# A change to a kernel

A Trainium2 kernel in Tile. Each change is traced through the code before it is run; then its result is given, and at the end why.

## The inputs

From the reference program:

~~~python
D_MODEL = 1024
BATCH = 1
SEQ = 1024
DEPTH = 1
N_Q_HEADS = 8
N_KV_HEADS = 2
HEAD_DIM = 64
Q_GROUP = N_Q_HEADS // N_KV_HEADS
ATTN_WIDTH = N_Q_HEADS * HEAD_DIM
KV_WIDTH = N_KV_HEADS * HEAD_DIM
WINDOW = 128
BLOCK = 128
N_BUCKETS = 32
MAX_DISTANCE = 128
NEG_INF = -1e30
SSM_WIDTH = D_MODEL // 2
SSM_GROUP = 16
SSM_GROUPS = SSM_WIDTH // SSM_GROUP
SSM_STATE = 64
DT_MIN = 1e-3
DT_MAX = 1e-1
N_BRANCHES = 2
D_FF = 4 * D_MODEL
IN_WIDTH = ATTN_WIDTH + 2 * KV_WIDTH + SSM_WIDTH + N_BRANCHES * D_MODEL
SPLITS = (ATTN_WIDTH, ATTN_WIDTH + KV_WIDTH, ATTN_WIDTH + 2 * KV_WIDTH,
          ATTN_WIDTH + 2 * KV_WIDTH + SSM_WIDTH, ATTN_WIDTH + 2 * KV_WIDTH + SSM_WIDTH + D_MODEL)
RMS_EPS = 1e-6
kernel_name = "hybrid_swa_sink_s5_gated_block"
_drawn_inputs = setup_inputs
def setup_inputs(seed: int = 0) -> dict:
    key = jax.random.key(seed)
    ks = jax.random.split(key, 24)
    f32 = jnp.float32
    nrm = lambda k, shape, scale: jax.random.normal(k, shape, f32) * scale
    n_idx = jnp.arange(SSM_STATE, dtype=f32)
    return {
        "x": jax.random.normal(ks[0], (BATCH, SEQ, D_MODEL), f32),
        "norm_mix_pre": 1.0 + nrm(ks[1], (DEPTH, D_MODEL), 0.05),
        "norm_mix_post": 1.0 + nrm(ks[2], (DEPTH, D_MODEL), 0.05),
        "norm_mlp_pre": 1.0 + nrm(ks[3], (DEPTH, D_MODEL), 0.05),
        "norm_mlp_post": 1.0 + nrm(ks[4], (DEPTH, D_MODEL), 0.05),
        "w_in": nrm(ks[5], (DEPTH, D_MODEL, IN_WIDTH), D_MODEL ** -0.5),
        "rel_bias": nrm(ks[6], (N_BUCKETS, N_Q_HEADS), 0.5),
        "sinks": nrm(ks[7], (DEPTH, N_Q_HEADS), 0.5),
        "lam_re": -0.5 + nrm(ks[8], (DEPTH, SSM_GROUPS, SSM_STATE), 0.02),
        "lam_im": math.pi * n_idx + nrm(ks[9], (DEPTH, SSM_GROUPS, SSM_STATE), 0.02),
        "log_dt": jax.random.uniform(ks[10], (DEPTH, SSM_GROUPS), f32,
                                     math.log(DT_MIN), math.log(DT_MAX)),
        "b_re": nrm(ks[11], (DEPTH, SSM_GROUPS, SSM_STATE, SSM_GROUP), SSM_GROUP ** -0.5),
        "b_im": nrm(ks[12], (DEPTH, SSM_GROUPS, SSM_STATE, SSM_GROUP), SSM_GROUP ** -0.5),
        "c_re": nrm(ks[13], (DEPTH, SSM_GROUPS, SSM_GROUP, SSM_STATE), SSM_STATE ** -0.5),
        "c_im": nrm(ks[14], (DEPTH, SSM_GROUPS, SSM_GROUP, SSM_STATE), SSM_STATE ** -0.5),
        "d_skip": nrm(ks[15], (DEPTH, SSM_WIDTH), 1.0),
        "w_glu": nrm(ks[16], (DEPTH, SSM_WIDTH, SSM_WIDTH), SSM_WIDTH ** -0.5),
        "w_attn_branch": nrm(ks[17], (DEPTH, ATTN_WIDTH, D_MODEL), ATTN_WIDTH ** -0.5),
        "w_ssm_branch": nrm(ks[18], (DEPTH, SSM_WIDTH, D_MODEL), SSM_WIDTH ** -0.5),
        "w_out": nrm(ks[19], (DEPTH, D_MODEL, D_MODEL), D_MODEL ** -0.5),
        "w_ff_in": nrm(ks[20], (DEPTH, D_MODEL, D_FF), D_MODEL ** -0.5),
        "w_ff_out": nrm(ks[21], (DEPTH, D_FF, D_MODEL), D_FF ** -0.5),
    }
def setup_inputs(seed=0):
    import zlib
    import numpy as np
    out = dict(_drawn_inputs(seed))
    spreads = {}
    factors = {'sinks': 23.348, 'lam_re': 64.0, 'b_re': 2.729, 'b_im': 2.8, 'c_re': 2.741, 'c_im': 2.772}
    for name, (base, spread) in spreads.items():
        noise = np.random.default_rng([zlib.crc32(name.encode()), seed]).standard_normal(out[name].shape)
        drawn = base * np.exp(spread * noise) if base else spread * noise
        out[name] = __import__('jax').numpy.asarray(drawn.astype(out[name].dtype))
    for name, factor in factors.items():
        out[name] = (out[name] * factor).astype(out[name].dtype)
    return out
~~~

## The kernel

This version passes the check below. Parts that the changes do not touch are left out, as marked.

~~~python
# ... lines 1 to 3 stand in the diff
from concourse import mybir
from concourse.masks import make_identity
F32 = mybir.dt.float32
F32R = mybir.dt.float32r
I32 = mybir.dt.int32
BF16 = mybir.dt.bfloat16
AF = mybir.ActivationFunctionType
ALU = mybir.AluOpType
D = 1024
L = 1024
P = 128
NH, NKV, DH, G = 8, 2, 64, 4
NBK = 32
SW = 512
EPS = 1e-6
C_Q, C_K, C_U, C_GA, C_GS = 0, 512, 768, 1280, 2304
NC = 16
# ... lines 21 to 23 left out
class Recorder:
    def __init__(self, ops, eng):
        self.ops, self.eng = ops, eng
    def __getattr__(self, name):
        return lambda *a, **k: self.ops.append(lambda: getattr(self.eng, name)(*a, **k))
class WeightQueue:
    RAW, HL = 2, 3
    def __init__(self, blk, raws):
        self.blk = blk
# ... lines 33 to 59 stand in the diff
        self.live -= n
class Block:
    def __init__(self, ctx, tc, I, out):
        self.tc, self.nc, self.I, self.out = tc, tc.nc, I, out
        pool = lambda name, bufs, **kw: ctx.enter_context(tc.tile_pool(name=name, bufs=bufs, **kw))
        self.const = pool("const", 1)
        self.b16 = pool("b16", 6)
        self.r8 = pool("r8", 6)
        self.r4 = pool("r4", 2)
        self.t2 = pool("t2", 5)
        self.rawp = pool("raw", 2)
# ... lines 71 to 74 left out
        self.side = []
        self.lo_eng = None
        self.fine = False
        self.wq = WeightQueue(self, self.weights())
    def big(self, shape, dt=F32R):
        return self.b16.tile([P] + shape, dt, tag="b16", name="b16")
    def r(self, shape, dt=F32):
        return self.r8.tile([P] + shape, dt, tag="r8", name="r8")
    def t(self, shape, dt=F32):
        return self.t2.tile([P] + shape, dt, tag="t2", name="t2")
    def small(self, n, name):
        return self.sm.tile([P, n], F32, tag=name, name=name)
    def q(self, shape, dt=F32):
        return self.r4.tile([P] + shape, dt, tag="r4", name="r4")
    def ps(self):
        return self.psp.tile([P, 512], F32, tag="ps", name="ps")
    def split_w(self, src, shape, big=False):
        nc = self.nc
        if big:
            hi, lo = self.big(shape), self.big(shape)
        else:
# ... lines 96 to 103 stand in the diff
            nc.scalar.activation(out=hi, in_=src, func=AF.Copy)
            (eng or nc.vector).tensor_tensor(out=lo, in0=src, in1=hi.bitcast(F32), op=ALU.subtract)
        else:
            nc.scalar.activation(out=hi, in_=src, func=AF.Copy, scale=scale)
            nc.vector.scalar_tensor_tensor(out=lo, in0=src, scalar=scale, in1=hi.bitcast(F32),
                                           op0=ALU.mult, op1=ALU.subtract)
    def mm3(self, ps, terms, first=True, last=True):
        n = len(terms)
        for i, ((ah, al), (bh, bl)) in enumerate(terms):
            self.nc.tensor.matmul(ps, lhsT=ah, rhs=bh, start=first and i == 0, stop=False)
            self.nc.tensor.matmul(ps, lhsT=ah, rhs=bl, start=False, stop=False)
            self.nc.tensor.matmul(ps, lhsT=al, rhs=bh, start=False, stop=last and i == n - 1)
    def tick(self, n=1):
        while n and self.side:
            try:
                next(self.side[0])
                n -= 1
            except StopIteration:
                self.side.pop(0)
    def micro(self, n=2):
        if self.fine:
            self.tick(n)
    def drain(self):
        while self.side:
            self.tick()
    def weights(self):
        I = self.I
# ... lines 131 to 133 left out
        def rows(k, c):
            return lambda raw: raw[:, 0:k * c].rearrange("p (k c) -> p k c", k=k)
        def cols(w, c0, k=8):
            v = rows(k, 256)
            src = w[:, c0:c0 + 256].rearrange("(k p) c -> p k c", p=P)
            half = lambda i: (lambda raw: v(raw)[:, :, i * P:(i + 1) * P])
            if k == 8:
                return [(v, src)], [(half(0), [8, P]), (half(1), [8, P])]
            return [(v, src)], [(v, [k, 256])]
        for gp in range(2):
            vq = lambda raw: raw.rearrange("p (k a g d) -> p k a g d", k=8, a=2, g=2)
            parts = []
            for a in range(2):
                c0 = C_Q + a * 256 + gp * P
                parts.append(((lambda a: lambda raw: vq(raw)[:, :, a].rearrange("p k g d -> p k (g d)"))(a),
                              wi[:, c0:c0 + P].rearrange("(k p) c -> p k c", p=P)))
            pc = [((lambda g: lambda raw: vq(raw)[:, :, :, g])(g), [8, 2, DH]) for g in range(2)]
            out.append((parts, pc))
        out.append(cols(wi, C_K))
        for cp in range(2):
            out.append(cols(wi, C_U + cp * 256))
        for dp in range(4):
            va = rows(G, 256)
            parts = [((lambda a: lambda raw: va(raw)[a * DH:(a + 1) * DH])(a),
                      wab[a * 256:(a + 1) * 256, dp * 256:(dp + 1) * 256].rearrange("(g p) c -> p g c", p=DH)) for a in range(2)]
            out.append((parts, [(va, [G, 256])]))
            out.append(cols(wi, C_GA + dp * 256))
# ... lines 161 to 169 left out
        def full_rows(w, c):
            v = rows(2, D)
            pc = [((lambda j: lambda raw: rows(2, D)(raw)[:, j])(j), [D]) for j in range(2)]
            return [(v, w[c * 256:(c + 1) * 256].rearrange("(k p) c -> p k c", p=P))], pc
        for _ in W_OUT_PASSES:
            for k in range(4):
                out.append(full_rows(wo, k))
        ff1 = lambda c: cols(f1, c * 256)
        ff2 = lambda c: full_rows(f2, c)
        out.append(ff1(0))
        for c in range(NC - 1):
            out.append(ff1(c + 1))
            out.append(ff2(c))
        out.append(ff2(NC - 1))
        return out
    def consts(self):
# ... lines 186 to 188 left out
        warm = self.small(1, "warm")
        nc.vector.memset(warm, 1.0)
        nc.scalar.activation(out=warm, in_=warm, func=AF.Sqrt)
    def stats(self, src):
        nc = self.nc
        ss, ms, s0 = (self.small(1, n) for n in ("ss", "ms", "s0"))
        junk = self.t([D], BF16)
        nc.scalar.activation(out=junk, in_=src, func=AF.Square, accum_out=ss)
        nc.vector.tensor_scalar(out=ms, in0=ss, scalar1=1.0 / D, scalar2=EPS, op0=ALU.mult, op1=ALU.add)
        nc.scalar.activation(out=s0, in_=ms, func=AF.Sqrt)
        return ms, s0
    def rstd(self, st):
        nc = self.nc
        ms, s0 = st
        r0, e, r1 = (self.small(1, n) for n in ("r0", "e", "r1"))
        nc.vector.reciprocal(out=r0, in_=s0)
        self.micro()
        nc.vector.scalar_tensor_tensor(out=e, in0=r0, scalar=ms, in1=r0, op0=ALU.mult, op1=ALU.mult)
        self.micro()
        nc.vector.tensor_scalar(out=e, in0=e, scalar1=-0.5, scalar2=1.5, op0=ALU.mult, op1=ALU.add)
        self.micro()
        nc.vector.tensor_tensor(out=r1, in0=r0, in1=e, op=ALU.mult)
        self.micro()
        return r1
    def to_T(self, src, hi, lo, o):
        for b in range(2):
            ps = self.ps()
            for k in range(4):
                self.nc.tensor.transpose(ps[:, k * P:(k + 1) * P], src[:, (4 * b + k) * P:(4 * b + k + 1) * P], self.ident)
            v = ps.rearrange("p (k t) -> p k t", k=4)
            self.split(v, hi[:, 4 * b:4 * b + 4, o:o + P], lo[:, 4 * b:4 * b + 4, o:o + P])
            self.micro(4)
    def pre_norm(self):
        nc, I = self.nc, self.I
        x = I["x"][0]
        xs = []
        for pr in range(4):
            xt = self.r([2, D])
            src = x[pr * 256:(pr + 1) * 256].rearrange("(a p) d -> p a d", p=P)
            if pr == 0:
                nc.sync.dma_start(out=xt[:, 0, :], in_=src[:, 0, :])
# ... lines 230 to 239 stand in the diff
        st = [self.stats(tiles[0]), self.stats(tiles[1])]
        def scale(t):
            r = self.rstd(st[t])
# ... lines 243 to 255 stand in the diff
        for ps in gen:
            pass
        return ps
    def proj_halves(self, piece, h, x=None):
        ps = self.ps()
        wh, wl = piece
        if len(wh.shape) == 4:
            wh, wl = (w.rearrange("p k a d -> p k (a d)") for w in piece)
        xh, xl = (x or self.hT)[h]
        for kk in range(2):
            self.mm3(ps, [((wh[:, k, :], wl[:, k, :]), (xh[:, k, :], xl[:, k, :])) for k in range(4 * kk, 4 * kk + 4)],
                     kk == 0, kk == 1)
            yield ps
    def q_evac(self, ps, g, h):
        qh, ql = self.qa
        sl = slice(4 * h, 4 * h + 4)
        self.split(ps.rearrange("p (n t) -> p n t", n=4), qh[:, sl, g, :], ql[:, sl, g, :], scale=DH ** -0.5)
    def k_evac(self, ps, h):
        sl = slice(512 * h, 512 * h + 512)
        self.split(ps, self.kT[:, 0, sl], self.kT[:, 1, sl])
    def v_evac(self, vt, h):
        nc = self.nc
        pt = self.ps()
        for b in range(4):
            nc.tensor.transpose(pt[:, b * P:(b + 1) * P], vt[:, b * P:(b + 1) * P], self.ident)
# ... lines 281 to 313 stand in the diff
            ps = self.proj(piece, h)
            if h:
# ... lines 316 to 322 stand in the diff
            ps = self.proj(piece, h)
            if h:
# ... lines 325 to 331 stand in the diff
            vt.append(self.t([512]))
            ps = self.proj(piece, h)
            if h:
# ... lines 335 to 341 stand in the diff
            self.v_evac(vt[h], h)
        next(bias, None)
    def small_loads(self):
        nc, I, c = self.nc, self.I, self.const
        dma = nc.sync.dma_start
        A, B = self.r([2048]), self.r([2048])
        self.tabA, self.tabB = A, B
        rl = self.t([3 * P + 2])[0:16]
        self.rows = rl[:, 0:3 * P].rearrange("q (c p) -> q c p", c=3)
        self.ldt = rl[:, 3 * P:3 * P + 2]
        dma(out=self.rows[:, 0, :], in_=I["lam_re"][0].rearrange("(q a) p -> q (a p)", a=2))
        dma(out=self.rows[:, 1, :], in_=I["lam_im"][0].rearrange("(q a) p -> q (a p)", a=2))
        dma(out=self.ldt, in_=I["log_dt"].rearrange("o (q a) -> (o q) a", a=2))
        self.BC = B[:, 288:800].rearrange("p (c q e) -> p c q e", c=2, q=16)
        for c_, nm in ((0, "b_re"), (1, "b_im")):
            for a in range(2):
                dma(out=self.BC[a * DH:(a + 1) * DH, c_], in_=I[nm][0].rearrange("(q a) p c -> a p q c", a=2)[a])
        self.csrc = self.t([2, 4, DH])
        for c_, nm in ((0, "c_re"), (1, "c_im")):
            dma(out=self.csrc[:, c_], in_=I[nm][0].rearrange("(k g) d p -> (g d) k p", k=4))
        self.dsk = c.tile([P, 4], F32, name="dsk")
        dma(out=self.dsk, in_=I["d_skip"].rearrange("o (k p) -> p (o k)", p=P))
        ro = self.t([P + NH])[0:NBK]
        self.oh, self.rb = ro[:, 0:P], ro[:, P:P + NH]
        dma(out=self.rb, in_=I["rel_bias"])
        dma(out=self.oh, in_=I["onehot"])
        self.sink = c.tile([P, NH], F32, name="sink")
        dma(out=self.sink, in_=I["sinks"].to_broadcast([P, NH]))
    def bias_setup(self):
        nc = self.nc
        yield
        ps = self.ps()
        nc.tensor.matmul(ps[0:NH, 0:P], lhsT=self.rb, rhs=self.oh, start=True, stop=True)
        vec = self.t([3, P])[0:NH]
        nc.vector.memset(vec, -1e30)
        nc.vector.tensor_copy(vec[:, 1, :], ps[0:NH, 0:P])
        self.nsink = self.const.tile([P, NH], F32, name="nsink")
        nc.vector.tensor_scalar(out=self.nsink, in0=self.sink, scalar1=-1.0, scalar2=None, op0=ALU.mult)
        yield
        w = 3 * P - 1
        vd = self.dram.tile([NH, P, w], F32, name="vecd")
        vec = vec.rearrange("h a j -> h (a j)")[:, 0:w]
        nc.sync.dma_start(out=vd, in_=vec.unsqueeze(1).to_broadcast([NH, P, w]))
        yield
        self.bias = self.r([NH, 256])
        nc.sync.dma_start(
            out=self.bias,
            in_=bass.AP(vd.tensor, vd.offset + P - 1, [[w - 1, P], [P * w, NH], [1, 256]]),
        )
    def a_scores(self, n, kv, st):
# ... lines 392 to 394 left out
        S, mx = st["S"], st["mx"]
        pr = slice(kv * DH, kv * DH + DH)
        for gp in range(2):
            ps = self.ps().rearrange("p (g s) -> p g s", g=2)
            for gi in range(2):
                g = gp * 2 + gi
                h = kv * G + g
                self.mm3(ps[:, gi, 0:kk], [((qh[pr, n, g, :], ql[pr, n, g, :]),
                                            (self.kT[pr, 0, k0:k0 + kk], self.kT[pr, 1, k0:k0 + kk]))])
            for gi in range(2):
                h = kv * G + gp * 2 + gi
                nc.vector.tensor_tensor_reduce(
                    out=S[:, h, 0:kk], in0=ps[:, gi, 0:kk], in1=self.bias[:, h, b0:256],
                    op0=ALU.add, op1=ALU.max, scale=1.0, scalar=-3.0e38, accum_out=mx[:, h:h + 1])
    def a_softmax(self, n, kv, st):
        nc = self.nc
        kk = 256 if n else P
        S = st["S"]
        hs = slice(kv * G, kv * G + G)
        nm, rs, es, rd = (self.small(G, a) for a in ("nm", "rs", "es", "rd"))
        nc.vector.scalar_tensor_tensor(out=nm, in0=st["mx"][:, hs], scalar=-1.0, in1=self.nsink[:, hs], op0=ALU.mult, op1=ALU.min)
        nc.vector.tensor_tensor(out=es, in0=self.sink[:, hs], in1=nm, op=ALU.add)
        for g in range(G):
            h = kv * G + g
            nc.scalar.activation(out=S[:, h, 0:kk], in_=S[:, h, 0:kk], func=AF.Exp,
                                 bias=nm[:, g:g + 1], accum_out=rs[:, g:g + 1])
        nc.scalar.activation(out=es, in_=es, func=AF.Exp)
        nc.vector.tensor_tensor(out=rs, in0=rs, in1=es, op=ALU.add)
# ... lines 423 to 425 left out
    def a_trans(self, n, kv, st):
        for c in range(2 if n else 1):
            PT = self.q([2, 512], F32R)
            st["PT", kv, c] = PT
            ps = self.ps()
            for g in range(G):
                self.nc.tensor.transpose(ps[:, g * P:(g + 1) * P], st["S"][:, kv * G + g, c * P:(c + 1) * P], self.ident)
            self.split(ps, PT[:, 0, :], PT[:, 1, :])
    def a_pv(self, n, kv, st):
        qh, ql = self.qa
        nch = 2 if n else 1
        po = self.ps()
        kb = n - nch + 1
        PT = [st["PT", kv, c] for c in range(nch)]
        self.mm3(po, [((self.v[:, 0, kb + c, :], self.v[:, 1, kb + c, :]),
                       (PT[c][:, 0, :], PT[c][:, 1, :])) for c in range(nch)])
        pr = slice(kv * DH, kv * DH + DH)
# ... lines 443 to 448 stand in the diff
            if n < 8:
                st = {"S": self.r([NH, 256]), "mx": self.small(NH, "mx")}
                self.a_scores(n, 0, st)
            if prev:
# ... lines 453 to 459 stand in the diff
                self.a_pv(n - 1, 0, prev)
# ... lines 461 to 472 stand in the diff
        if o_re is not None:
            tt(out=o_re, in0=ar, in1=br, op=ALU.mult)
            tt(out=tmp[0], in0=ai, in1=bi, op=ALU.mult)
        if o_im is not None:
            tt(out=o_im, in0=ar, in1=bi, op=ALU.mult)
            tt(out=tmp[1], in0=ai, in1=br, op=ALU.mult)
        if o_re is not None:
            tt(out=o_re, in0=o_re, in1=tmp[0], op=ALU.subtract)
        if o_im is not None:
            tt(out=o_im, in0=o_im, in1=tmp[1], op=ALU.add)
    def dexp(self, v, x, new):
# ... lines 484 to 486 left out
        v.tensor_scalar(out=n, in0=x, scalar1=1.4426950408889634, scalar2=12582912.0, op0=ALU.mult, op1=ALU.add)
        v.tensor_scalar(out=n, in0=n, scalar1=-12582912.0, scalar2=None, op0=ALU.add)
        v.scalar_tensor_tensor(out=r, in0=n, scalar=-0.693359375, in1=x, op0=ALU.mult, op1=ALU.add)
        v.scalar_tensor_tensor(out=r, in0=n, scalar=2.12194440e-4, in1=r, op0=ALU.mult, op1=ALU.add)
        v.tensor_scalar(out=p, in0=r, scalar1=1.0 / 5040, scalar2=None, op0=ALU.mult)
        for k in (720, 120, 24, 6, 2):
            v.scalar_tensor_tensor(out=p, in0=p, scalar=1.0 / k, in1=r, op0=ALU.add, op1=ALU.mult)
        v.scalar_tensor_tensor(out=p, in0=p, scalar=1.0, in1=r, op0=ALU.add, op1=ALU.mult)
        v.tensor_scalar(out=p, in0=p, scalar1=1.0, scalar2=None, op0=ALU.add)
        v.tensor_scalar(out=ni, in0=n, scalar1=127.0, scalar2=8388608.0, op0=ALU.add, op1=ALU.mult)
        v.tensor_tensor(out=p, in0=p, in1=ni.bitcast(F32), op=ALU.mult)
        return p
    def ssm_tables(self):
# ... lines 500 to 502 left out
        def play():
            for op in ops:
                op()
                yield
            ops.clear()
        yield
        A, B = self.tabA, self.tabB
        at = [0]
# ... lines 511 to 514 left out
        PW = B[:, 0:288].rearrange("p (c t q) -> p c t q", c=2, t=9)
# ... lines 516 to 519 left out
        ps = self.ps()
# ... lines 521 to 525 left out
        yield
# ... lines 527 to 553 left out
        pr, pi = PW[:, 0], PW[:, 1]
# ... lines 555 to 674 left out
    def u_proj(self):
        nc = self.nc
        self.ud = self.dram.tile([SW, 8, P], F32, name="ud")
        for cp in range(2):
            ut = self.r([2, 8, P])
            for ci in range(2):
                piece = self.wq.get()
                for h in range(2):
                    for i, ps in enumerate(self.proj_halves(piece, h)):
                        if i == 1:
                            if h:
                                self.wq.done()
                                self.wq.pump()
                            nc.scalar.activation(out=ut[:, ci, :, 64 * h:64 * h + 64], in_=ps.rearrange("p (k j) -> p j k", j=8), func=AF.Copy)
                            if h:
                                c0 = cp * 256 + ci * P
                                nc.sync.dma_start(out=self.ud[c0:c0 + P], in_=ut[:, ci])
                        yield
    def ssm(self):
# ... lines 694 to 721 left out
        def macc(hf, dst, src, i, n):
# ... lines 723 to 730 left out
            v.tensor_tensor(out=dst, in0=dst, in1=t1, op=ALU.add)
        def scan(hf):
            Fv = F[hf].rearrange("p c q (a b) -> p c q a b", b=8)
            for b in range(1, 8):
                macc(hf, Fv[:, :, :, :, b], Fv[:, :, :, :, b - 1], 0, 16)
                yield
            for j, i in ((1, 7), (2, 8), (4, 9), (8, 10)):
                macc(hf, Fv[:, :, :, j:16, 7], Fv[:, :, :, 0:16 - j, 7], i, 16 - j)
                yield
            for b in range(7):
                macc(hf, Fv[:, :, :, 1:16, b], Fv[:, :, :, 0:15, 7], b, 15)
                yield
        def outputs(hf):
            for gb in range(4):
# ... lines 745 to 747 left out
                for gi in range(4):
                    gg = gb // 2 * 8 + gb % 2 + 2 * gi
                    rr = slice(gb % 2 * DH, gb % 2 * DH + DH)
# ... lines 751 to 755 left out
                nc.scalar.activation(out=y2, in_=ps, func=AF.Square)
                v.tensor_scalar(out=y2, in0=y2, scalar1=0.044715, scalar2=1.0, op0=ALU.mult, op1=ALU.add)
                v.tensor_tensor(out=w, in0=y2, in1=ps, op=ALU.mult)
                yield
                nc.scalar.activation(out=w, in_=w, func=AF.Tanh, scale=GELU_C)
                g4 = lambda a: a.rearrange("p (g k) -> p g k", g=4)
                v.scalar_tensor_tensor(out=zt[:, gb % 2:8:2, :], in0=g4(w), scalar=1.0, in1=g4(ps), op0=ALU.add, op1=ALU.mult)
                yield
# ... lines 764 to 770 left out
        yield
        for hf in range(2):
            inputs(hf)
            yield
        load2(0)
        yield from scan(0)
        yield from outputs(0)
        load2(1)
        yield from scan(1)
        yield from outputs(1)
        yield
    def stage1(self):
        nc = self.nc
        self.md = self.dram.tile([D, L], F32, name="md")
        qh, ql = self.qa
        for dp in range(4):
            ab = self.wq.get()
            for di in range(2):
# ... lines 789 to 800 stand in the diff
                                   (qh[:, 4 * h:4 * h + 4, g, :], ql[:, 4 * h:4 * h + 4, g, :])) for g in range(G)])
                    if (di, h) == (1, 1):
                        self.wq.done()
# ... lines 804 to 811 stand in the diff
        zh = [self.r([2, L], F32R) for _ in range(2)]
        zl = [self.r([2, L], F32R) for _ in range(2)]
        for c in range(2):
            nc.sync.dma_start(out=zf[c], in_=self.zd[c * 256:(c + 1) * 256].rearrange("(k p) i c -> p k (i c)", p=P))
        yield
        for h in range(2):
            sl = slice(512 * h, 512 * h + 512)
            for c in range(2):
                self.split(zf[c][:, :, sl], zh[c][:, :, sl], zl[c][:, :, sl])
        yield
        self.zz = (self.big([4, L]), self.big([4, L]))
        for mp in range(2):
            wh, wl = self.wq.get()
            for mi in range(2):
                m = mp * 2 + mi
                cs = slice(mi * P, mi * P + P)
                for h in range(2):
                    sl = slice(512 * h, 512 * h + 512)
                    ps = self.ps()
                    self.mm3(ps, [((wh[:, k, cs], wl[:, k, cs]), (zh[k // 2][:, k % 2, sl], zl[k // 2][:, k % 2, sl]))
                                  for k in range(4)])
                    if (mi, h) == (1, 1):
                        self.wq.done()
                        self.wq.pump()
# ... lines 836 to 838 left out
                    hi, lo = (z[:, m].rearrange("p (k i) -> p i k", i=8)[:, 4 * h:4 * h + 4, :] for z in self.zz)
                    self.split(sg.rearrange("p (i k) -> p i k", i=4), hi, lo)
    def stage2(self):
        nc = self.nc
        zh, zl = self.zz
        mf = [self.r([2, L]) for _ in range(2)]
        sg4 = [self.r([2, L]) for _ in range(2)]
        def gate(piece, h, sg):
            nc.scalar.activation(out=sg, in_=self.proj(piece, h), func=AF.Sigmoid)
        def merge(sb, d, h, sg, out):
            cs = slice(d % 2 * P, d % 2 * P + P)
            sl = slice(512 * h, 512 * h + 512)
# ... lines 851 to 853 left out
            self.mm3(ps, [((sb[0][:, k, cs], sb[1][:, k, cs]), (zh[:, k, sl], zl[:, k, sl])) for k in range(4)])
            nc.vector.tensor_tensor(out=sg, in0=sg, in1=ps, op=ALU.mult)
            nc.vector.tensor_tensor(out=out, in0=sg, in1=ma, op=ALU.add)
        for dp in range(2):
            sb = self.wq.get()
            for di in range(2):
                piece = self.wq.get()
                for h in range(2):
                    sg = self.t([512])
                    gate(piece, h, sg)
                    if h:
                        self.wq.done()
                    merge(sb, dp * 2 + di, h, sg, mf[dp][:, di, 512 * h:512 * h + 512])
                    self.wq.pump()
            self.wq.done()
        for dp in range(2):
            for di in range(2):
                piece = self.wq.get()
                for h in range(2):
                    gate(piece, h, sg4[dp][:, di, 512 * h:512 * h + 512])
                self.wq.done()
                self.wq.pump()
        self.mT = [(self.big([8, 512]), self.big([8, 512])) for _ in range(2)]
        sb = [self.wq.get() for _ in range(2)]
        for h in range(2):
            sl = slice(512 * h, 512 * h + 512)
            hi, lo = self.mT[h]
            for dp in range(2):
                for di in range(2):
                    d = 4 + dp * 2 + di
                    m = self.t([512])
                    merge(sb[dp], d, h, sg4[dp][:, di, sl], m)
                    self.split(mf[dp][:, di, sl], hi[:, dp * 2 + di, :], lo[:, dp * 2 + di, :], eng=nc.gpsimd)
                    self.split(m, hi[:, d, :], lo[:, d, :])
        self.wq.done(2)
        self.wq.pump()
    def mix_norm(self, jobs, last):
        nc = self.nc
        x = self.I["x"][0]
        xx, s1, s2 = {}, {}, {}
# ... lines 894 to 899 stand in the diff
                    xp = self.r([2, D])
# ... lines 901 to 924 stand in the diff
        self.g1, self.g2 = self.q([D]), self.q([D])
        nc.sync.dma_start(out=self.g1, in_=I["norm_mix_post"].to_broadcast([P, D]))
        nc.sync.dma_start(out=self.g2, in_=I["norm_mlp_pre"].to_broadcast([P, D]))
        self.x1d = self.dram.tile([L, D], F32, name="x1d")
        self.h2 = [(self.big([8, 512]), self.big([8, 512]))]
        for tiles in W_OUT_PASSES:
            acc = [[self.ps() for _ in range(2)] for _ in tiles]
            for k in range(8):
                wh, wl = self.wq.get()
                for t, ac in zip(tiles, acc):
                    mh, ml = self.mT[t // 4]
                    ts = slice(t % 4 * P, t % 4 * P + P)
                    a, b = mh[:, k, ts], ml[:, k, ts]
                    for c in range(2):
                        cs = slice(512 * c, 512 * c + 512)
                        nc.tensor.matmul(ac[c], lhsT=a, rhs=wh[:, cs], start=k == 0, stop=False)
                        nc.tensor.matmul(ac[c], lhsT=a, rhs=wl[:, cs], start=False, stop=False)
                        nc.tensor.matmul(ac[c], lhsT=b, rhs=wh[:, cs], start=False, stop=k == 7)
                self.wq.done()
                self.wq.pump()
                self.tick()
            jobs = []
            for i, t in enumerate(tiles):
                if i % 2 == 0:
                    op = self.r([2, D])
                o = op[:, i % 2, :]
                for c in range(2):
                    nc.scalar.activation(out=o[:, c * 512:(c + 1) * 512], in_=acc[i][c], func=AF.Copy)
                jobs.append((t, o))
            if tiles[-1] >= 4 and len(self.h2) == 1:
                self.drain()
                self.h2.append((self.big([8, 512]), self.big([8, 512])))
            self.side.append(self.mix_norm(jobs, tiles[-1] == 7))
            self.tick()
    def mlp(self):
        nc, I = self.nc, self.I
        acc = None
        hid = {}
        def ff1_group(piece, c, m, h):
            ps = self.proj(piece, h, self.h2)
# ... lines 965 to 967 left out
            sl = slice(h * 512, h * 512 + 512)
# ... lines 969 to 971 left out
        def ff1(c):
            new_hid(c)
            for m in range(2):
                piece = self.wq.get()
                for h in range(2):
                    ff1_group(piece, c, m, h)
                self.wq.done()
                self.wq.pump()
        def ff2(cs, ws, t, n):
            ts = slice(t * P, t * P + P)
            ns = slice(n * 512, n * 512 + 512)
            ps = self.ps()
            self.mm3(ps, [((hid[c][0][:, k, ts], hid[c][1][:, k, ts]), (ws[c][k][0][:, ns], ws[c][k][1][:, ns]))
                          for c in cs for k in range(2)])
# ... lines 986 to 988 left out
        for i in range(3):
# ... lines 990 to 992 left out
            first.append(self.wq.get())
            ff1_group(first[i], c, m, 0)
            self.tick(2)
        self.drain()
        for i in range(3):
            c, m = divmod(i, 2)
            ff1_group(first[i], c, m, 1)
            self.wq.done()
            self.wq.pump()
        piece = self.wq.get()
        for h in range(2):
            ff1_group(piece, 1, 1, h)
        self.wq.done()
        self.wq.pump()
        for c in range(NC - 2):
            if c:
                ff1(c + 1)
            ws = {c: [self.wq.get() for _ in range(2)]}
            if acc is None:
                acc = [self.big([4, D], F32) for _ in range(2)]
            for t in range(8):
                for n in range(2):
                    ps = ff2([c], ws, t, n)
                    a = acc[t // 4][:, t % 4, n * 512:(n + 1) * 512]
                    if c == 0:
                        nc.scalar.activation(out=a, in_=ps, func=AF.Copy)
                    else:
                        nc.vector.tensor_tensor(out=a, in0=a, in1=ps, op=ALU.add)
            self.wq.done(2)
            self.wq.pump()
            del hid[c]
        ff1(NC - 1)
        self.mlp_tail(acc, ff2)
    def mlp_tail(self, acc, ff2):
        nc, I = self.nc, self.I
        cs = [NC - 2, NC - 1]
        g = self.q([D])
        nc.sync.dma_start(out=g, in_=I["norm_mlp_post"].to_broadcast([P, D]))
        ws = {c: [self.wq.get(c == NC - 1 and k == 1) for k in range(2)] for c in cs}
        x1 = []
# ... lines 1033 to 1072 stand in the diff
                pass
            self.stage2()
            self.mix_out()
            self.mlp()
def bucket_onehot():
    import numpy as np
    d = np.arange(P)
    half = NBK // 2
    large = half + (np.log(np.maximum(d, 1).astype(np.float32) / half) / math.log(128 / half) * (NBK - half)).astype(np.int32)
# ... lines 1082 to 1088 left out
def kernel(**inputs):
    import numpy as _np
    import concourse.bacc as _bacc
    import concourse.tile as _tile
    from concourse.bass_utils import run_bass_kernel_spmd as _run
    nc = _bacc.Bacc("TRN2", target_bir_lowering=False, num_devices=1)
    arrays, I = {}, {}
    for name in _INS + ["onehot"]:
        a = bucket_onehot() if name == "onehot" else _np.ascontiguousarray(inputs[name])
        arrays[f"in_{name}_dram"] = a
        I[name] = nc.dram_tensor(f"in_{name}_dram", a.shape, mybir.dt.from_np(a.dtype), kind="ExternalInput").ap()
    out = nc.dram_tensor("out_0_dram", (1, L, D), F32, kind="ExternalOutput").ap()
# ... lines 1101 to 1105 left out
~~~

## The check

Each version is built for the chip and then run in the instruction-level simulator with its race detector on. The run must end, and the outputs must be finite and agree with the reference within bounds. A version can fail by a data race, a semaphore race, a deadlock, NaN or inf, wrong values, a read of memory that it has not written, or a refusal by the build. The simulator fills memory that was never written with NaN and refuses most reads of bytes that still belong to an earlier tile. Tile gives a tile its slot at its first write; tiles of one tag take their slots in the order in which the code first writes them, while other ready work may be reordered; a deadlock over slots is found when the kernel is built.

## Change 1, to the kernel above

~~~diff
--- before.py
+++ after.py
@@ -1,3 +1,4 @@
+import itertools
 import math
 from contextlib import ExitStack
 import concourse.bass as bass
@@ -33,27 +34,41 @@
         self.raws = raws
         self.loaded = []
         self.n_load = 0
+        self.in_use = 0
         self.ready = []
+        self.pending = []
         self.live = 0
-    def load(self):
-        while len(self.loaded) < self.RAW and self.n_load < len(self.raws):
+    def load(self, n=RAW):
+        while self.in_use < n and self.n_load < len(self.raws):
             parts, pieces = self.raws[self.n_load]
             raw = self.blk.rawp.tile([P, 2048], F32, tag="raw", name="raw")
             for view, src in parts:
                 self.blk.nc.sync.dma_start(out=view(raw), in_=src)
             self.loaded.append((raw, list(pieces)))
             self.n_load += 1
+            self.in_use += 1
     def pump(self, force=False):
+        self.flush()
         while self.loaded and (self.live + len(self.ready) < self.HL or force):
             raw, pieces = self.loaded[0]
             view, shape = pieces.pop(0)
-            if not pieces:
+            last = not pieces
+            if last:
                 self.loaded.pop(0)
             big = not pieces and not self.loaded
-            self.ready.append(self.blk.split_w(view(raw), shape, big))
-            self.load()
+            piece, lo = self.blk.split_w(view(raw), shape, big)
+            self.ready.append(piece)
+            self.pending.append((lo, last))
+    def flush(self):
+        for lo, last in self.pending:
+            lo()
+            self.in_use -= last
+        self.pending = []
+        self.load()
     def get(self, force=False):
-        self.pump(force)
+        if force or not self.ready:
+            self.pump(force)
+        self.flush()
         self.live += 1
         return self.ready.pop(0)
     def done(self, n=1):
@@ -96,8 +111,8 @@
             hi = self.hlp.tile([P] + shape, F32R, tag="hi", name="hi")
             lo = self.hlp.tile([P] + shape, F32R, tag="lo", name="lo")
         nc.scalar.activation(out=hi, in_=src, func=AF.Copy)
-        (self.lo_eng or nc.vector).tensor_tensor(out=lo, in0=src, in1=hi.bitcast(F32), op=ALU.subtract)
-        return hi, lo
+        eng = self.lo_eng or nc.vector
+        return (hi, lo), lambda: eng.tensor_tensor(out=lo, in0=src, in1=hi.bitcast(F32), op=ALU.subtract)
     def split(self, src, hi, lo, scale=None, eng=None):
         nc = self.nc
         if scale is None:
@@ -230,10 +245,13 @@
                 g = self.q([D])
                 nc.sync.dma_start(out=g, in_=I["norm_mix_pre"].to_broadcast([P, D]))
                 nc.sync.dma_start(out=xt[:, 1, :], in_=src[:, 1, :])
+                self.wq.load(1)
             else:
                 nc.sync.dma_start(out=xt, in_=src)
             if pr == 1:
                 self.wq.load()
+            if pr == 2:
+                self.small_loads()
             xs.append(xt)
         self.hT = [(self.big([8, 512]), self.big([8, 512])) for _ in range(2)]
         tiles = [xs[t // 2][:, t % 2, :] for t in range(8)]
@@ -243,13 +261,13 @@
             nc.vector.scalar_tensor_tensor(out=tiles[t], in0=tiles[t], scalar=r, in1=g, op0=ALU.mult, op1=ALU.mult)
         scale(0)
         for tt in range(8):
-            if tt + 2 < 8:
-                st.append(self.stats(tiles[tt + 2]))
+            if tt == 0:
+                self.wq.pump()
             if tt + 1 < 8:
                 scale(tt + 1)
             self.to_T(tiles[tt], *self.hT[tt // 4], (tt % 4) * P)
-            if tt == 2:
-                self.wq.pump()
+            if tt + 2 < 8:
+                st.append(self.stats(tiles[tt + 2]))
             yield tt
     def proj(self, piece, h, x=None):
         gen = self.proj_halves(piece, h, x)
@@ -281,33 +299,40 @@
         pv = pt.rearrange("p (b c) -> p b c", b=4)
         self.split(pv, self.v[:, 0, 4 * h:4 * h + 4, :], self.v[:, 1, 4 * h:4 * h + 4, :])
     def qkv(self):
+        self.lo_eng = self.nc.gpsimd
         norm = self.pre_norm()
-        for tt in norm:
-            if tt == 0:
-                self.small_loads()
-                tables = self.ssm_tables()
-                bias = self.bias_setup()
-                next(tables)
-                next(bias)
-            if tt == 3:
-                break
-        self.side.append(tables)
+        next(norm)
+        next(norm)
+        self.lo_eng = None
         self.qa = (self.big([8, G, P]), self.big([8, G, P]))
         pieces = [self.wq.get() for _ in range(3)]
-        self.fine = True
-        for g in range(3):
-            self.q_evac(self.proj(pieces[g], 0), g, 0)
-            next(norm, None)
-        for _ in norm:
-            pass
+        tables = self.ssm_tables()
+        bias = self.bias_setup()
+        ps = {}
+        for qt in range(4):
+            h = qt // 2
+            if qt == 2:
+                for gen in (tables, bias):
+                    next(gen)
+                self.side.append(tables)
+                self.fine = True
+            for g in range(3):
+                if qt % 2 == 0:
+                    ps[g] = self.ps()
+                wh, wl = (w.rearrange("p k a d -> p k (a d)") for w in pieces[g])
+                ts = slice(qt % 2 * 256, qt % 2 * 256 + 256)
+                xh, xl = self.hT[h]
+                self.mm3(ps[g][:, ts], [((wh[:, k, :], wl[:, k, :]), (xh[:, k, ts], xl[:, k, ts])) for k in range(8)])
+                if g < 2:
+                    next(norm, None)
+                if qt % 2:
+                    self.q_evac(ps[g], g, h)
+                    if h:
+                        self.wq.done()
+                        self.wq.pump()
         self.fine = False
         next(bias)
-        for g in range(3):
-            ps = self.proj(pieces[g], 1)
-            self.wq.done()
-            self.wq.pump()
-            self.q_evac(ps, g, 1)
-            self.tick(14)
+        self.tick(20)
         next(bias)
         piece = self.wq.get()
         for h in range(2):
@@ -316,7 +341,7 @@
                 self.wq.done()
                 self.wq.pump()
             self.q_evac(ps, 3, h)
-            self.tick(14)
+            self.tick(20)
         self.kT = self.r([2, L], F32R)
         piece = self.wq.get()
         for h in range(2):
@@ -325,7 +350,7 @@
                 self.wq.done()
                 self.wq.pump()
             self.k_evac(ps, h)
-            self.tick(14)
+            self.tick(20)
         piece = self.wq.get()
         vt = []
         for h in range(2):
@@ -335,7 +360,7 @@
                 self.wq.done()
                 self.wq.pump()
             self.nc.scalar.activation(out=vt[h], in_=ps, func=AF.Copy)
-            self.tick(14)
+            self.tick(20)
         self.drain()
         self.v = self.r([2, 8, P], F32R)
         for h in range(2):
@@ -443,6 +468,9 @@
         pv = po.rearrange("p (g t) -> p g t", g=G)
         self.split(pv[pr], qh[pr, n, :, :], ql[pr, n, :, :])
     def attention(self, filler):
+        def fill(n):
+            for _ in range(n):
+                next(filler, None)
         prev = None
         for n in range(9):
             st = {}
@@ -453,7 +481,7 @@
                 self.a_trans(n - 1, 0, prev)
             if n < 8:
                 self.a_softmax(n, 0, st)
-            next(filler, None)
+            fill(1)
             if n < 8:
                 self.a_scores(n, 1, st)
             if prev:
@@ -461,12 +489,10 @@
                 self.a_trans(n - 1, 1, prev)
             if n < 8:
                 self.a_softmax(n, 1, st)
-            next(filler, None)
+            fill(1 if n else 2)
             if prev:
                 self.a_pv(n - 1, 1, prev)
             prev = st
-        for _ in filler:
-            pass
     def cmul(self, eng, o_re, o_im, a, b, tmp):
         tt = eng.tensor_tensor
         (ar, ai), (br, bi) = a, b
@@ -789,12 +815,12 @@
                 d = dp * 2 + di
                 piece = self.wq.get()
                 for h in range(2):
-                    ps = self.proj(piece, h)
+                    for ps in self.proj_halves(piece, h):
+                        yield False
                     if h:
                         self.wq.done()
                     sg = self.t([512])
                     nc.scalar.activation(out=sg, in_=ps, func=AF.Sigmoid)
-                    self.tick(self.rate)
                     pa = self.ps()
                     cs = slice(di * P, di * P + P)
                     self.mm3(pa, [((ab[0][:, g, cs], ab[1][:, g, cs]),
@@ -804,8 +830,7 @@
                     self.wq.pump()
                     nc.vector.tensor_tensor(out=sg, in0=sg, in1=pa, op=ALU.mult)
                     nc.sync.dma_start(out=self.md[d * P:(d + 1) * P, 512 * h:512 * h + 512], in_=sg)
-                    self.tick(self.rate)
-                    yield
+                    yield True
     def glu(self):
         nc = self.nc
         zf = [self.r([2, L]) for _ in range(2)]
@@ -894,6 +919,27 @@
         n = len(jobs)
         add = nc.vector if last else nc.gpsimd
         for i in range(n + 4):
+            if 0 <= i - 4 < n:
+                j = i - 4
+                t, o = jobs[j]
+                self.to_T(o, *self.h2[t // 4], t % 4 * P)
+            if 0 <= i - 3 < n:
+                j = i - 3
+                t, o = jobs[j]
+                r = self.rstd(s2[j])
+                nc.vector.tensor_scalar(out=o, in0=o, scalar1=r, scalar2=None, op0=ALU.mult)
+            if 0 <= i - 2 < n:
+                j = i - 2
+                t, o = jobs[j]
+                s2[j] = self.stats(xx[j])
+                nc.gpsimd.tensor_tensor(out=o, in0=xx[j], in1=self.g2, op=ALU.mult)
+                nc.sync.dma_start(out=self.x1d[t * P:t * P + P], in_=xx[j])
+            if 0 <= i - 1 < n:
+                j = i - 1
+                t, o = jobs[j]
+                r = self.rstd(s1[j])
+                nc.vector.scalar_tensor_tensor(out=o, in0=o, scalar=r, in1=self.g1, op0=ALU.mult, op1=ALU.mult)
+                add.tensor_tensor(out=xx[j], in0=xx[j], in1=o, op=ALU.add)
             if i < n:
                 t, o = jobs[i]
                 if i % 2 == 0:
@@ -901,24 +947,6 @@
                 xx[i] = xp[:, i % 2, :]
                 nc.sync.dma_start(out=xx[i], in_=x[t * P:t * P + P])
                 s1[i] = self.stats(o)
-            if 0 <= i - 1 < n:
-                j = i - 1
-                t, o = jobs[j]
-                r = self.rstd(s1[j])
-                nc.vector.scalar_tensor_tensor(out=o, in0=o, scalar=r, in1=self.g1, op0=ALU.mult, op1=ALU.mult)
-                add.tensor_tensor(out=xx[j], in0=xx[j], in1=o, op=ALU.add)
-                s2[j] = self.stats(xx[j])
-                nc.gpsimd.tensor_tensor(out=o, in0=xx[j], in1=self.g2, op=ALU.mult)
-            if 0 <= i - 2 < n:
-                j = i - 2
-                t, o = jobs[j]
-                nc.sync.dma_start(out=self.x1d[t * P:t * P + P], in_=xx[j])
-                r = self.rstd(s2[j])
-                nc.vector.tensor_scalar(out=o, in0=o, scalar1=r, scalar2=None, op0=ALU.mult)
-            if 0 <= i - 4 < n:
-                j = i - 4
-                t, o = jobs[j]
-                self.to_T(o, *self.h2[t // 4], t % 4 * P)
             yield
     def mix_out(self):
         nc, I = self.nc, self.I
@@ -1033,40 +1061,49 @@
         for q in range(2):
             x1.append(self.big([4, D], F32))
             nc.sync.dma_start(out=x1[q], in_=self.x1d[q * 512:(q + 1) * 512].rearrange("(a p) d -> p a d", p=P))
-        def finish(t, st):
-            a = acc[t // 4][:, t % 4, :]
-            r = self.rstd(st)
-            xx = x1[t // 4][:, t % 4, :]
-            nc.vector.scalar_tensor_tensor(out=a, in0=a, scalar=r, in1=g, op0=ALU.mult, op1=ALU.mult)
-            nc.vector.tensor_tensor(out=xx, in0=xx, in1=a, op=ALU.add)
-            nc.sync.dma_start(out=self.out[0, t * P:(t + 1) * P, :], in_=xx)
+        def finish(t, ss):
+            a, xx = acc[t // 4][:, t % 4, :], x1[t // 4][:, t % 4, :]
+            ms, s0 = self.small(1, "ms"), self.small(1, "s0")
+            nc.vector.tensor_tensor(out=ms, in0=ss[:, 0:1], in1=ss[:, 1:2], op=ALU.add)
+            nc.vector.tensor_scalar(out=ms, in0=ms, scalar1=1.0 / D, scalar2=EPS, op0=ALU.mult, op1=ALU.add)
+            nc.scalar.activation(out=s0, in_=ms, func=AF.Sqrt)
+            r = self.rstd((ms, s0))
+            for cs in ((slice(0, 512), slice(512, D)) if t == 7 else (slice(0, D),)):
+                nc.vector.scalar_tensor_tensor(out=a[:, cs], in0=a[:, cs], scalar=r, in1=g[:, cs], op0=ALU.mult, op1=ALU.mult)
+                nc.vector.tensor_tensor(out=xx[:, cs], in0=xx[:, cs], in1=a[:, cs], op=ALU.add)
+                nc.sync.dma_start(out=self.out[0, t * P:(t + 1) * P, cs], in_=xx[:, cs])
         prev = None
         for t in range(8):
             a = acc[t // 4][:, t % 4, :]
+            ss = self.small(2, "ss2")
             for n in range(2):
                 ps = ff2(cs, ws, t, n)
+                if prev and n == 0:
+                    finish(*prev)
                 an = a[:, n * 512:(n + 1) * 512]
                 nc.vector.tensor_tensor(out=an, in0=an, in1=ps, op=ALU.add)
-            st = self.stats(a)
-            if prev:
-                finish(*prev)
-            prev = (t, st)
+                junk = self.t([512], BF16)
+                nc.scalar.activation(out=junk, in_=an, func=AF.Square, accum_out=ss[:, n:n + 1])
+            prev = (t, ss)
         finish(*prev)
     def run(self):
         with self.tc.manual_schedule():
             self.consts()
             self.qkv()
-            self.attention(self.u_proj())
+            s1 = self.stage1()
+            self.attention(itertools.chain(self.u_proj(), s1))
             self.lo_eng = self.nc.gpsimd
             self.side.append(self.ssm())
             self.tick()
-            self.rate = 3
-            for i, _ in enumerate(self.stage1()):
-                if i == 13:
+            groups = 0
+            for whole in s1:
+                self.tick(2)
+                groups += whole
+                if groups == 13 and whole:
                     self.drain()
                     glu = self.glu()
                     next(glu)
-                if i == 14:
+                if groups == 14 and whole:
                     next(glu)
             self.lo_eng = None
             for _ in glu:
~~~

### Trace

1. Hunks in diff order.
   - `WeightQueue`: `in_use` counts raw slots. The `lo` subtraction is deferred into `pending`. `load` now runs in `flush`, no longer inside the `pump` loop. This touches tags `raw`, `hi`, `lo` and `b16`.
   - `split_w` returns a pair and a closure.
   - `pre_norm`: `load(1)`, earlier `small_loads`, pump at tile 0, stats after the transposes.
   - `qkv`: q projected in quarters of 256 columns, three PSUM tiles held, `tick(20)`.
   - `attention`: 19 fills, no final exhaustion.
   - `stage1`: yields False twice, then True.
   - `mix_norm`: stages reordered.
   - `mlp_tail`: sum of squares in halves in `ss2`.
   - `run`: `itertools.chain`, group counting.

2. Queue at the start. `load(1)` and then `load()` give `loaded` = [raw0, raw1] with `in_use` 2. Each has two q pieces. The first `pump` has `live + len(ready)` = 0, so it splits raw0 p0, raw0 p1 (last, raw1 still loaded) and raw1 p0. None is `big`. Three `get` calls find `ready` non-empty. The first one's `flush` emits three `lo` instructions, drops `in_use` to 1, and loads raw2. The raw tile's slot is asked for only after its last reader is emitted, so two slots suffice. `eng` is captured at split time, so resetting `lo_eng` does not alter these three. They read SBUF only, legal on GpSimd.

3. Quarter projections. Does each read written columns? Two `next(norm)` calls write tiles 0 and 1, which is qt 0. The `next` calls for g 0 and 1 produce tiles 2,3 before qt 1, 4,5 before qt 2 and 6,7 before qt 3. Each quarter is covered. The second quarter's start=True clears the bank's bits, not its data (the Trainium skill, PSUM page). The first quarter's group of 24 matmuls is over and its columns are not accumulated again, so both column halves keep their values. `q_evac` comes after both.

4. `bias` gets four `next` calls: at qt 2, after `fine = False`, after `tick(20)`, and at the end with a default. Those match its three yields and the end. `tables` gets its first `next` at qt 2 and then joins `side`. `small_loads` at pr 2 supplies `tabA` and `rb` beforehand. The r8 tag then holds four x tiles and B, 5 of 6, since A takes its slot only at its first write.

5. `attention`: fills are 1+2 at n = 0, then 2 for each of n = 1..8, so 19. `u_proj` yields 2·2·2·2 = 16 times. Three reach `s1`: False, False, True. The fill at n = 8 that completes group (0, 0, h=0) reads q blocks 0..3, whose `a_pv` is long emitted. `run` keeps its own reference to `s1`, so iteration continues. `groups` counts 15 remaining groups and hits 13 and 14 once each with `whole`, so `glu` is started.

6. Now the `big` flag: `big = not pieces and not self.loaded`. The old loop reloaded after every split, so one popped raw always left another until the list ended. The new loop does not reload. Question: can one pump empty `loaded` midway? After `flush`, `pending` is empty and `loaded` holds exactly two raws. With a and b pieces left in them and k = 3 − live − ready splits, `big` arises midway when k reaches a + b. For k = 1 it cannot, since a + b is at least 2.

7. Where is k = 2? In `stage1` at (di, h) = (1, 1), `done()` for the gate piece and `done()` for `ab` precede a single `pump`. Before those calls, pieces split = pieces finished + 3.
   - dp 0: the pump at di 0 splits the next `ab`. Loaded is then [next gate raw (2), following `ab` (1)]. k = 2 takes both gate pieces, and the `ab` raw remains, so nothing is big.
   - dp 1 and dp 2: for dp 1 the same. For dp 2 the next group is dp 3, and the second raw is the first `glu` raw. Again one raw remains.
   - dp 3: the pump at di 0 takes the first `glu` piece. The following pieces in `get` order are the second `glu` piece and then stage2's first `sb`.

8. Piece shapes there: the raws for `w_glu` and `w_ssm_branch` are in left-out lines. The printed `cols` returns a single piece `(v, [k, 256])` for k other than 8. `glu` and `merge` index k in 0..3 with 256 columns, which is that form. After the flush at di 1, h 0, `loaded` = [glu1 (1 piece), sb0 (1 piece)]. Were both glu pieces one raw, a would still be 1 and b 1. With k = 2 the second split pops sb0, `pieces` is empty and `loaded` is empty. So `big` is True, and sb0 is built with `self.big(shape), self.big(shape)`.

9. b16 has 6 slots. At that moment `hT` holds 4 and `qa` 2. The last `pa` matmuls reading `qa` are emitted before this pump, so `qa` can be released. sb0's `hi` takes one of its slots in this pump. Its `lo` is written at the next flush, the first `get` of `glu`, and takes the other.

10. Next, `glu` creates `self.zz = (self.big([4, L]), self.big([4, L]))` and writes it after its first `get`, so after both sb0 tiles. Who could release two slots?
    - `hT` is still read by `gate` through `self.proj` in the first two `dp` loops of `stage2`.
    - sb0 is read by `merge(sb, ...)` in stage2's first dp, whose `mm3` also reads `zh, zl = self.zz`.

    Thus zz's first write waits for a release of sb0 or `hT`. sb0's release waits on a matmul that needs zz. The last `hT` reads follow those merges on the in-order tensor queue, and the `hi`/`lo` weight slots behind them also wait on `done`. The cycle closes regardless of timing.

11. Could sb0's split slip behind zz? Tiles of one tag are first written in code order, and `hi` and `lo` both precede zz. No other holder frees a slot: 4 + 2 = 6.

12. Remaining places. `mix_norm`: stage i−1 writes `xx`, the next trip's stage i−2 takes stats and stores it, i−3 scales, i−4 transposes. Each value is produced one trip earlier. `mlp_tail`: `ss[:, n:n+1]` is written for both n before `finish` of the following trip reads it; `ms` and `s0` are 1 wide. At t = 7 the two column slices cover 1024. Nothing there fails.

13. Weighing: the quarter accumulation, the generators and the tail close on their lines. The weight queue's early `big` takes the two b16 slots that `zz` needs, with `hT` holding the other four. The only reliance on unseen lines is the single-piece form of the w_ssm_branch raw, which `cols` supports. The forecast is a slot deadlock reported while the kernel is built.

Verdict before the run: it deadlocks (chance of passing: 7 in 100).

### Result

The version deadlocked.

~~~text
DeadlockException: Deadlock detected!
Tile b16_3704 (needed by I-3728, InstActivation from kernel.py::119) is waiting for a slot of tag 'b16' (without tag= or offset=, a tile's tag is its name) of pool 'b16' (bufs=6); all of that tag's slots are held by b16_131, b16_132, b16_133, b16_134, b16_3699, b16_3700.
Tile raw_3868 (needed by I-3869, InstDMACopy from kernel.py::46) is waiting for a slot of tag 'raw' (without tag= or offset=, a tile's tag is its name) of pool 'raw' (bufs=2); all of that tag's slots are held by raw_3708, raw_3710.
If the tiles on a line above must be live at the same time, raise bufs= for their tag or give some of them another tag.
  line 1138, in kernel: with _tile.TileContext(nc) as tc:
~~~

## Trying a fix

Steps 6 to 10 found it: b16_131 to b16_134 are `hT`, b16_3699 and b16_3700 the `big` pair for `sb0`, b16_3704 `zz`, first written by `split` at line 119. `raw_3868` stalls behind it. `big` must mean the whole weight list's end.

~~~diff
--- before.py
+++ after.py
@@ -56,5 +56,5 @@
             if last:
                 self.loaded.pop(0)
-            big = not pieces and not self.loaded
+            big = last and not self.loaded and self.n_load == len(self.raws)
             piece, lo = self.blk.split_w(view(raw), shape, big)
             self.ready.append(piece)
~~~

Only the last piece can now be `big`; it is split by the forced `get` in `mlp_tail`, where `h2` is finished and `acc`, this pair and `x1` need 2 + 2 + 2 = 6 slots. Every other piece uses `hi` and `lo`, still limited by `live + len(ready)` below 3. `zz` then takes the slots of `qa`. The risk is a second fault in `mix_norm` or the tail, which the deadlock hid; their order reads sound. Chance of passing: 86 in 100.

The patched version passed the check.

The run confirms that the narrower `big` cures the fault: the build ends and the outputs agree, though the patched version was not run on a chip. It adds no order of its own, and the deferred `lo` and the refill in `flush` stay. The forecast's doubt about `mix_norm` and the tail brought no second fault, but no run tested those hunks alone. That `sb0` is one piece still rests on left-out lines.

## Why change 1 failed

The deciding rule comes from the check: a tile takes its slot at its first write, and tiles of one tag are first written in code order. `zz` therefore waits behind `sb0`'s pair, and `sb0` is freed only after a `merge` that reads `zz`.

Before the change, `self.load()` ran after every split, so `loaded` was empty at the flag's test only once the list had run out.

On a chip. The build stops while the instructions are being ordered, so no program exists and nothing reaches a chip.

The trace in hindsight. The forecast was right. Steps 6 to 10 decided it: the flag evaluated without a reload, two splits at the last `stage1` pump, then 4 `hT` tiles plus 2 `sb0` tiles against 6 slots with `zz` waiting.

Step 8 rested on left-out weight-list lines. It inferred the single-piece form from the printed `cols`, and the message's holders fit that. The result settles step 11, since b16_3699 and b16_3700 hold their slots while b16_3704 waits. The patched version supports the closures in steps 2 to 5 and 12 as far as the simulator check goes.

To carry over. When a refill is moved out of a queue's loop, recheck each condition that reads the queue's emptiness as "end of list". Evaluate it at each call that can take all the remaining entries before the next refill: this depends on the pieces left in the queue as well as on how many the call may take. Then see which pool its result selects.
